# A change to a kernel

A Trainium2 kernel in raw Bass. Each change is traced through the code before it is run; then its result is given, and at the end why.

## The inputs

From the reference program:

~~~python
D_MODEL = 1024
BATCH = 1
SEQ = 512
DEPTH = 2
GRID_W = 64
CTX_LEN = 256
EPS = 1e-6
F32 = jnp.float32
A_HEADS = 4
A_HEAD_DIM = 64
A_WIDTH = A_HEADS * A_HEAD_DIM
A_CHUNK = 128
B_HEADS = 8
B_NOPE = 64
B_ROPE = 32
B_QK = B_NOPE + B_ROPE
B_V = 64
B_WIDTH = B_HEADS * B_V
B_Q_RANK = 256
B_KV_RANK = 128
B_QBLOCK = 128
ROPE_THETA = 10000.0
C_HEADS = 4
C_DK = 64
C_DV = 64
C_KWIDTH = C_HEADS * C_DK
C_WIDTH = C_HEADS * C_DV
C_CHUNK = 64
D_MIX = A_WIDTH + B_WIDTH + C_WIDTH
IN_SPLITS = (A_WIDTH, A_WIDTH, B_Q_RANK, B_KV_RANK, B_ROPE, C_KWIDTH, C_KWIDTH, C_KWIDTH, C_WIDTH, C_WIDTH)
D_IN = sum(IN_SPLITS)
SPLIT_IDX = tuple(sum(IN_SPLITS[:i + 1]) for i in range(len(IN_SPLITS) - 1))
P_HEADS = 8
P_KEY_DIM = 256
P_N_KEYS = 128
P_N_EXPERTS = P_N_KEYS * P_N_KEYS
P_TOPK = 16
P_TOKEN_BLOCK = 128
kernel_name = 'hybrid_dit_gmlp_mla_hgrn2_peer'
_drawn_inputs = setup_inputs
def setup_inputs(seed: int = 0) -> dict:
    key = jax.random.key(seed)
    ks = jax.random.split(key, 26)
    def nrm(k, shape, scale=1.0):
        return jax.random.normal(k, shape, dtype=F32) * scale
    def gain(k, shape):
        return 1.0 + 0.02 * jax.random.normal(k, shape, dtype=F32)
    return {
        'x': nrm(ks[0], (BATCH, SEQ, D_MODEL)),
        'c': nrm(ks[1], (BATCH, D_MODEL)),
        'ctx': nrm(ks[2], (BATCH, CTX_LEN, D_MODEL)),
        'c_ctx': nrm(ks[3], (D_MODEL,)),
        'ln1_w': gain(ks[4], (DEPTH, D_MODEL)),
        'ln2_w': gain(ks[5], (DEPTH, D_MODEL)),
        'w_mod': nrm(ks[6], (DEPTH, D_MODEL, 6 * D_MODEL), 0.5 * D_MODEL ** -0.5),
        'b_mod': nrm(ks[7], (DEPTH, 6 * D_MODEL), 0.02),
        'w_in': nrm(ks[8], (DEPTH, D_MODEL, D_IN), D_MODEL ** -0.5),
        'w_out': nrm(ks[9], (DEPTH, D_MIX, D_MODEL), D_MIX ** -0.5),
        'a_norm_w': gain(ks[10], (DEPTH, A_WIDTH)),
        'a_w_s': nrm(ks[11], (DEPTH, A_HEADS, A_CHUNK, A_CHUNK), A_CHUNK ** -0.5),
        'a_b_s': gain(ks[12], (DEPTH, A_HEADS, A_CHUNK)),
        'b_q_norm_w': gain(ks[13], (DEPTH, B_Q_RANK)),
        'b_w_uq': nrm(ks[14], (DEPTH, B_Q_RANK, B_HEADS * B_QK), B_Q_RANK ** -0.5),
        'b_kv_norm_w': gain(ks[15], (DEPTH, B_KV_RANK)),
        'b_w_ukv': nrm(ks[16], (DEPTH, B_KV_RANK, B_HEADS * (B_NOPE + B_V)), B_KV_RANK ** -0.5),
        'b_q_head_norm_w': gain(ks[17], (DEPTH, B_QK)),
        'b_k_head_norm_w': gain(ks[18], (DEPTH, B_QK)),
        'c_lb_logits': nrm(ks[19], (DEPTH, 2, C_KWIDTH)),
        'c_out_norm_w': gain(ks[20], (DEPTH, C_DV)),
        'p_w_q': nrm(ks[21], (DEPTH, D_MODEL, P_HEADS * P_KEY_DIM), D_MODEL ** -0.5),
        'p_sub_keys': nrm(ks[22], (DEPTH, P_HEADS, 2, P_N_KEYS, P_KEY_DIM // 2), (P_KEY_DIM // 2) ** -0.5),
        'p_u': nrm(ks[23], (DEPTH, P_N_EXPERTS, D_MODEL), D_MODEL ** -0.5),
        'p_v': nrm(ks[24], (DEPTH, P_N_EXPERTS, D_MODEL), 1.0),
    }
def setup_inputs(seed=0):
    import zlib
    import numpy as np
    out = dict(_drawn_inputs(seed))
    spreads = {}
    factors = {'a_norm_w': 2.968,
     'a_b_s': 3.076,
     'b_q_norm_w': 7.634,
     'b_kv_norm_w': 4.848,
     'b_q_head_norm_w': 7.867,
     'b_k_head_norm_w': 6.51,
     'c_out_norm_w': 3.658}
    for name, (base, spread) in spreads.items():
        noise = np.random.default_rng([zlib.crc32(name.encode()), seed]).standard_normal(out[name].shape)
        drawn = base * np.exp(spread * noise) if base else spread * noise
        out[name] = __import__('jax').numpy.asarray(drawn.astype(out[name].dtype))
    for name, factor in factors.items():
        out[name] = (out[name] * factor).astype(out[name].dtype)
    return out
~~~

## The kernel

This version passes the check below. Parts that the changes do not touch are left out, as marked.

~~~python
from collections import defaultdict
from contextlib import ExitStack
import numpy as np
import concourse.bass as bass
from concourse import mybir
P = 128
DEPTH = 2
D = 1024
KD = D // P
NCTX, NLAT = 256, 512
T = NCTX + NLAT
NTT = T // P
# ... lines 13 to 28 left out
MOD_TILES = 6 * KD
MOD_FIRST = 2 * KD
MOD_LATER = DEPTH * MOD_TILES - MOD_FIRST
MOD_FRONT, MOD_OWN = 8, 32
MOD_NEXT = MOD_LATER - MOD_FRONT - MOD_OWN
MOD_AFTER = (20, 7, 7, 6)
IN_TILES, OUT_TILES, WQ_TILES, EXPERT_TILES = 18, 8, 16, 256
LAYER_TILES = IN_TILES + OUT_TILES + WQ_TILES + EXPERT_TILES
# ... lines 37 to 42 stand in the diff
PT_SLOTS = 3
PT_PAIRS = (BH * 4, BH * 3)
NEGMAX = 52
RINGS = (5, 6)
GROUPS = TB // 4
PAR = {"ln1": 0, "ln2": 8, "bqn": 16, "bkvn": 18, "qhw": 19, "khw": 20, "qrw": 21, "krw": 22, "conorm": 23}
NPAR = 24
# ... lines 50 to 67 left out
def segs_of(layer, context_too):
    return (LAT, CTX) if context_too or layer < DEPTH - 1 else (LAT,)
# ... lines 70 to 75 left out
    def upto(self, sem, k=1):
        self.n[sem] += k
        return self.at(sem, self.n[sem])
# ... lines 79 to 88 left out
def build_program(nc, mod_pairs, mod_tiles, tiles, x_in, consts, params, bmod, cond, cond_rows, arow, aws, bw, keys, lblog, rope, expert_pairs, rows0, rows1, gates, out):
    sem_ctx = ExitStack()
    def semaphore(name):
        return sem_ctx.enter_context(nc.semaphore(name))
# ... lines 93 to 112 left out
    hi_done = semaphore("hi_done")
    lo_done = semaphore("lo_done")
    tile_passed = semaphore("tile_passed")
    psum_V_full = semaphore("psum_V_full")
# ... lines 117 to 123 stand in the diff
    cond_ready = semaphore("cond_ready")
    lb_exp = semaphore("lb_exp")
    mod_landed = [semaphore("mod_landed%d" % m) for m in range(MOD_SLOTS)]
    mod_passed = semaphore("mod_passed")
    mod_added = semaphore("mod_added")
    mod_ready = semaphore("mod_ready")
    sq_ready = semaphore("sq_ready")
# ... lines 131 to 178 left out
    cond_landed = semaphore("cond_landed")
    cond_rows_ready = semaphore("cond_rows_ready")
    mix_lo = semaphore("mix_lo")
    mix_ready = semaphore("mix_ready")
    x_ready = semaphore("x_ready")
# ... lines 184 to 197 left out
    def place(name, shape, dt=F32, offset=None):
        size = int(np.prod(shape[1:])) * 4
        if offset is None:
            offset = at[0]
            at[0] += (size + 31) // 32 * 32
        return nc.alloc_sbuf_tensor_at(name, shape, dt, offset=offset)
    xT = place("xT", [P, KD, T])
    raw = place("raw", [P, RAW, D])
    SH = at[0]
    split_hi = place("split_hi", [P, SPLIT, KD, P], F32R)
    split_lo = place("split_lo", [P, SPLIT, KD, P], F32R)
    HB = at[0]
    h_hi = place("h_hi", [P, KD, T], F32R)
    h_lo = place("h_lo", [P, KD, T], F32R)
    CW = consts.shape[1]
    cst = place("cst", [P, CW])
    mod = place("mod", [P, DEPTH * MOD_TILES, 2])
    modA = place("modA", [P, DEPTH, 2, KD, 2])
    par = place("par", [P, DEPTH, NPAR])
    bm = place("bm", [P, DEPTH * MOD_TILES])
    lb = place("lb", [P, 8, 4])
    c_raw = place("c_raw", [P, KD, 2])
    small = place("small", [P, 160])
    first_key = place("first_key", [P, 4, 2])
    ident2 = place("ident2", [P, HALF])
    RB = at[0]
    assert RB + 75520 <= nc.sbuf_usable_end, (RB + 75520, nc.sbuf_usable_end)
    def in_r(name, offset, shape, dt=F32):
        assert offset + int(np.prod(shape[1:])) * 4 <= nc.sbuf_usable_end - RB, name
        return place(name, shape, dt, RB + offset)
    o = [0]
    def const(w):
        o[0] += w
        return cst[:, o[0] - w:o[0]]
    ident, ones, bones, iota = const(P), const(P), const(P), const(P)
    iota16 = const(TOPK)
    masks = const(NLB * 64).rearrange("p (l t) -> p l t", l=NLB)
    resets = const(T + 1)
    assert o[0] == CW
# ... lines 237 to 243 stand in the diff
    au = in_r("au", 0, [P, 2, T])
    av = in_r("av", 6144, [P, NTT, 256])
    bq = in_r("bq", 12288, [P, 2, T])
# ... lines 247 to 256 left out
    mixF = place("mixF", [P, KD, T], F32, HB)
    HL = HB + KD * T * 4
    av_sq = place("av_sq", [P, NTT, 256], F32, HL)
    vn = place("vn", [P, NTT, 256], F32, HL + 6144)
    cb = place("cb", [P, 4, T], F32, HB + 6144)
    states = place("states", [P, 4, NTT, P], F32, HL)
    khT = place("khT", [P, NTT, 4, P], F32, HL + 12288)
    lvls = (place("lvl0", [P, 2, NLB, P], F32, HL + 12288), place("lvl1", [P, 2, NLB, P], F32, SH),
            place("lvl2", [P, 2, NLB, P], F32, SH + 8192))
# ... lines 266 to 272 left out
    vt = place("vt", [P, NTT, BH // 2, 3 * BV], F32, SH)
    qn = in_r("qn", 52224, [P, 2, T])
    kn = in_r("kn", 58368, [P, 2, T])
    q_sq = place("q_sq", [P, T], F32, HL + 18432)
    k_sq = place("k_sq", [P, T], F32, HL + 21504)
    b_sq = in_r("b_sq", 39936, [P, 3, T])
    q_raw = place("q_raw", [P, T], F32, HL)
    q_rot = place("q_rot", [P, T], F32, HL + 3072)
    k_raw = place("k_raw", [P, T], F32, HL + 6144)
# ... lines 282 to 284 left out
    cond_r = place("cond_r", [P, 2, D], F32, SH + 18432)
    mod_prod = place("mod_prod", [P, D], F32, SH + 18432 + 8192)
    mod_sum = place("mod_sum", [P, MOD_OWN, 2], F32, SH + 18432 + 12288)
# ... lines 288 to 330 left out
    psV = nc.alloc_psum_tensor("psV", [P, 4, 512], F32)
# ... lines 332 to 359 left out
    def _(pe):
        seen = Counts()
# ... lines 362 to 379 left out
        def feature_tile(ring, segs, banks=2):
            w = next_tile()
            ps, full, free = (psA, psum_A_full, psum_A_free) if ring == "A" else (psV, psum_V_full, psum_V_free)
# ... lines 383 to 402 left out
        def sum_rows(segs, matrix, src, steps=1, rows=P):
            f = seen.bank(psum_A_free)
            pe.wait_ge(psum_A_free, seen.upto(psum_A_free, 2))
            for b, (s, n, _) in enumerate(segs):
                for k in range(steps):
                    ins = mm(psA[0:rows, f + b, 0:n], matrix, src(k)[:, s:s + n], k == 0, k == steps - 1,
                             last=k == steps - 1)
            ins.then_inc(psum_A_full, 2)
# ... lines 411 to 421 stand in the diff
            segs = segs_of(l, which == 0)
            f = seen.bank(psum_A_free)
            pe.wait_ge(psum_A_free, seen.upto(psum_A_free, 2))
            for k in range(KD):
# ... lines 426 to 433 left out
        def mod_tile(dst, slot):
            pe.wait_ge(raw_landed[slot], seen.upto(raw_landed[slot], 16))
            for c in range(KD):
                ins = nc.tensor.matmul(dst, raw[:, slot, c * P:(c + 1) * P], c_raw[:, c], start=c == 0, stop=c == KD - 1)
# ... lines 438 to 442 left out
                    feature_tile("A", both if t in (4, 5) or 8 <= t < 12 else own)
                else:
                    token_tile(own if t < 16 else both)
        def gated_mlp(l):
# ... lines 447 to 449 left out
            for hp in range(2):
                f = seen.bank(psum_V_free)
                pe.wait_ge(psum_V_free, seen.upto(psum_V_free, 2))
                for b, (s, n, _) in enumerate(segs):
                    for t in range(n // P):
                        tt = s // P + t
                        for hd in range(2):
                            h = 2 * hp + hd
                            ins = mm(psV[64 * hd:64 * hd + 64, f + b, t * P:(t + 1) * P], vn[:, tt, 64 * h:64 * h + 64],
                                     a_wsT[:, h], True, True, last=hd == 1)
                ins.then_inc(psum_V_full, 2)
        def hgrn(l):
# ... lines 462 to 479 left out
            for i in range(NTT - 1):
                f = seen.bank(psum_V_free)
                pe.wait_ge(psum_V_free, seen.upto(psum_V_free, 2))
# ... lines 483 to 491 left out
            def scores(u):
# ... lines 493 to 496 left out
                pe.wait_ge(psum_V_free, seen.upto(psum_V_free, 2))
# ... lines 498 to 509 left out
            def output(u, fo):
# ... lines 511 to 527 left out
                if end:
# ... lines 529 to 531 left out
                    pe.sem_inc(att_used, 1)
# ... lines 533 to 536 left out
            pe.wait_ge(psum_V_full, seen.n[psum_V_free])
            pe.sem_inc(unit_passed, 1)
# ... lines 539 to 548 left out
        def attention(l):
# ... lines 550 to 614 left out
            pe.wait_ge(psum_V_free, seen.n[psum_V_free] + 4)
# ... lines 616 to 675 left out
                feature_tile("V", segs_of(l, False))
        def route(l):
            segs = segs_of(l, False)
            pe.wait_ge(keys_landed, seen.upto(keys_landed, 16))
            def score(t):
                pe.wait_ge(q_ready, seen.upto(q_ready))
                f = seen.bank(psum_V_free)
                pe.wait_ge(psum_V_free, seen.upto(psum_V_free, 2))
# ... lines 684 to 689 left out
                feature_tile("A", segs)
# ... lines 691 to 702 left out
            if l == 0:
                f = seen.bank(psum_V_free)
                pe.wait_ge(psum_V_free, seen.upto(psum_V_free, 2))
# ... lines 706 to 722 left out
            if l == 0:
                modulate(MOD_NEXT - mod_done[0])
                pe.wait_ge(mod_passed, MOD_LATER)
                pe.sem_inc(psum_V_full, 2)
# ... lines 727 to 743 left out
        def experts(l):
# ... lines 745 to 770 left out
            def superblock(first=False, end=False):
# ... lines 772 to 782 left out
                apply_v(v0, 0, range(4, len(pieces)), first)
# ... lines 784 to 796 left out
            pe.wait_ge(psum_V_free, seen.n[psum_V_free] + 4)
            apply_u(next_tile())
            apply_u(next_tile())
            superblock(first=True)
# ... lines 801 to 811 left out
            for j, (_, count) in enumerate(GATHERED[l]):
                for k in range(KD):
                    y_ = y_token(j)[:, k]
                    c0 = k * count
                    o_ = y_bank(j, c0 // 512)[:, c0 % 512:c0 % 512 + count]
                    if count == P:
                        ins = nc.tensor.transpose(o_, y_, ident)
# ... lines 819 to 825 stand in the diff
        pe.sem_inc(psum_V_free, 4)
        pe.sem_inc(psum_A_free, 4)
        pe.sem_inc(gelu_ready, 2)
        modulation()
        for l in range(DEPTH):
# ... lines 831 to 841 left out
        pe.wait_ge(psum_V_full, seen.n[psum_V_free])
    @block.sync
    def _(sp):
        seen = Counts()
        def load(n, where=None):
            if n >= RAW:
                sp.wait_ge(hi_done, seen.at(hi_done, n - RAW + 1))
                sp.wait_ge(lo_done, seen.at(lo_done, n - RAW + 1))
            sp.dma_start(raw[:, n % RAW, :], tiles[tile_row(n) if where is None else where])\
               .then_inc(raw_landed[n % RAW], 16)
        def load_many(n, end):
# ... lines 853 to 856 left out
            if rounds:
                with sp.Fori(0, rounds) as i:
# ... lines 859 to 864 left out
        def load_pair(n, where):
            sp.wait_ge(hi_done, seen.at(hi_done, n + 2 - RAW))
            sp.wait_ge(lo_done, seen.at(lo_done, n + 2 - RAW))
            sp.dma_start(raw[:, n % RAW:n % RAW + 2, :], expert_pairs[where]).then_inc(raw_landed[n % RAW], 16)
        def load_pairs(l, first, end):
            rounds = (end - first) // 2
            with sp.Fori(0, rounds) as i:
                seen.enter(i, {hi_done: 4, lo_done: 4})
                for b in range(2):
                    load_pair(EX0[l] + 2 * (first + b), i * 2 + (l * EXPERT_TILES // 2 + first + b))
            seen.leave(rounds)
            for p in range(first + 2 * rounds, end):
                load_pair(EX0[l] + 2 * p, l * EXPERT_TILES // 2 + p)
        def later_modulation(first, count, n0):
            slots = [(n0 + n) % RAW for n in range(RAW)]
            for n, b in enumerate(slots):
                sp.wait_ge(hi_done, n0 - RAW + n + 1)
                sp.wait_ge(lo_done, n0 - RAW + n + 1)
                sp.dma_start(raw[:, b, :], mod_tiles[first + n]).then_inc(raw_landed[b], 16)
            with sp.Fori(0, count // RAW - 1) as i:
                seen.enter(i, {mod_passed: RAW})
                for n, b in enumerate(slots):
                    sp.wait_ge(mod_passed, seen.upto(mod_passed))
                    sp.dma_start(raw[:, b, :], mod_tiles[i * RAW + (first + RAW + n)]).then_inc(raw_landed[b], 16)
            seen.leave(count // RAW - 1)
            for n, b in enumerate(slots):
                sp.wait_ge(mod_passed, seen.upto(mod_passed))
                if n0 < EX0[0]:
# ... lines 893 to 900 stand in the diff
                load_many(done, OUT0[l])
                later_modulation(0, MOD_FRONT + MOD_OWN, OUT0[l])
                load_many(OUT0[l] + RAW, EX0[l])
                later_modulation(MOD_FRONT + MOD_OWN, MOD_NEXT, EX0[l])
# ... lines 905 to 910 left out
            with sp.Fori(0, (tb1 - tb0) // 2) as i:
                seen.enter(i, {gates_full: 2})
                for b in range(2):
                    sp.wait_ge(gates_full, seen.upto(gates_full))
                    sp.dma_start(gates.rearrange("q p t n -> t p q n")[i * 2 + (tb0 + b)],
                                 g_buf[:, b].rearrange("p (q k) t -> p q (k t)", q=NQUAD)).then_inc(g_stored[b], 16)
            seen.leave((tb1 - tb0) // 2)
            load_pairs(l, 3, EXPERT_TILES // 2)
            done = EX0[l] + EXPERT_TILES
# ... lines 920 to 929 stand in the diff
            pool.dma_start(a_norm[:], arow[l, :, 256:512]).then_inc(aw_landed, 16)
        a_weights(0)
        for b in range(2):
            seen.n[g_stored[b]] = 16
        for l in range(DEPTH):
# ... lines 935 to 939 left out
            if l == 0:
                pool.dma_start(cond_r[:], cond_rows).then_inc(cond_landed, 16)
# ... lines 942 to 994 left out
            pool.wait_ge(x_ready, 3 + 2 * l)
            if l + 1 < DEPTH:
                a_weights(l + 1)
        pool.dma_start(out, xT[:, :, NCTX:T]).then_inc(out_stored, 16)
        pool.wait_ge(out_stored, 16)
    @block.scalar
    def _(act):
        seen = Counts()
        seen.n[psum_A_free] = 4
        A = nc.scalar.activation
# ... lines 1005 to 1015 left out
        def pair(f):
            return psA[:, f:f + 2, :].rearrange("p b n -> p (b n)")
        def norm(l, which):
            segs = segs_of(l, which == 0)
            t0 = segs[-1][0]
            for k in range(KD):
                if k >= 2:
                    act.wait_ge(sq_used, seen.upto(sq_used))
                A(sq[:, k % 2, t0:T], xT[:, k, t0:T], ACT.Square).then_inc(sq_ready, 1)
# ... lines 1025 to 1040 left out
        def copy_pair(f, segs, fn, dst, rows=slice(0, P), src_rows=None, **kw):
# ... lines 1042 to 1045 left out
        def in_projection(l):
            own = segs_of(l, False)
            both = segs_of(l, True)
            for t in range(IN_TILES):
# ... lines 1050 to 1068 left out
                else:
                    dst = (av, ci)[(t - 14) // 2]
# ... lines 1071 to 1077 left out
            act.sem_inc(proj_ready, 1)
# ... lines 1079 to 1087 left out
        def hgrn(l):
# ... lines 1089 to 1100 left out
            act.sem_inc(khT_ready, 1)
# ... lines 1102 to 1117 left out
        def attention(l):
# ... lines 1119 to 1148 left out
            def project_k(h):
# ... lines 1150 to 1156 left out
                act.sem_inc(headsq, 1)
# ... lines 1158 to 1187 left out
            def exponent(n):
# ... lines 1189 to 1196 left out
                act.sem_inc(pt_ready, 1)
            def max_row(h):
# ... lines 1199 to 1204 left out
                act.sem_inc(max_ready, 1)
            def take_out(h):
# ... lines 1207 to 1211 left out
                for b, (s, n, _) in enumerate(own):
                    A(sums[r, s:s + n], psV[others, b, 0:n], ACT.Copy)
                    ins = A(mixF[r, 2 + h // 2, s:s + n], psV[r, b, 0:n], ACT.Copy)
# ... lines 1215 to 1219 left out
            for tt in range(NTT):
# ... lines 1221 to 1223 left out
                    ins = A(vt[:, tt, :, 2 * BV * odd:2 * BV * odd + BV],
                            psA[:, f, :].rearrange("p (a b c) -> p a b c", b=2, c=BV)[:, :, odd], ACT.Copy)
                ins.then_inc(psum_A_free, 1)
# ... lines 1227 to 1235 stand in the diff
                    exponent(NLAT)
                    if h:
                        take_out(h - 1)
# ... lines 1239 to 1255 left out
            if l == 0:
                for b in range(RAW):
                    seen.n[raw_landed[b]] += 16 * (MOD_FRONT + MOD_OWN) // RAW
# ... lines 1259 to 1264 left out
        def route(l):
            segs = segs_of(l, False)
            for t in range(WQ_TILES):
# ... lines 1268 to 1272 left out
                act.sem_inc(q_ready, 1)
# ... lines 1274 to 1278 left out
            act.sem_inc(htok_ready, 1)
            for tt in route_order(l):
# ... lines 1281 to 1290 left out
                act.sem_inc(sel_copied, 1)
# ... lines 1292 to 1295 left out
        def build_gates(l):
            tb0, tb1 = gate_blocks(l)
            with act.Fori(0, (tb1 - tb0) // 2) as i:
                seen.enter(i, {psum_A_full: 2 * GROUPS, psum_A_free: 2 * GROUPS, g_stored[0]: 16, g_stored[1]: 16})
                for b in range(2):
# ... lines 1301 to 1308 left out
                    act.sem_inc(gates_full, 1)
# ... lines 1310 to 1356 left out
                    weigh(spread[3 + c])
            assert unit[0] == UNITS[l]
            split_to(min(EX0[l] + EXPERT_TILES + 2, N_TILES))
        for b in range(2):
# ... lines 1361 to 1369 stand in the diff
        T0 = [0]
# ... lines 1371 to 1376 stand in the diff
            hgrn(l)
            attention(l)
            mix_split()
            for t in range(OUT_TILES):
                split_to(OUT0[l] + t + 3)
            act.wait_ge(x_ready, seen.upto(x_ready))
# ... lines 1383 to 1387 left out
    def _(dve):
        seen = Counts()
        seen.n[psum_V_free] = 4
        V = nc.vector
        splits = [0]
        def split_one():
# ... lines 1394 to 1400 left out
            V.tensor_tensor(split_lo[:, n % SPLIT].rearrange("p k n -> p (k n)"), raw[:, n % RAW, :],
                            split_hi[:, n % SPLIT].rearrange("p k n -> p (k n)").bitcast(F32), ALU.subtract).then_inc(lo_done, 1)
# ... lines 1403 to 1406 left out
        def norm(l, which):
# ... lines 1408 to 1410 left out
            def lo(k):
                dve.wait_ge(hhi_ready, seen.upto(hhi_ready))
                for s, n, j in segs:
                    shift = mod[:, l * 48 + which * 24 + k, j:j + 1]
# ... lines 1415 to 1427 left out
        def gated_mlp(l):
            t0 = 0 if l < DEPTH - 1 else NCTX // P
            dve.wait_ge(av_squared, seen.upto(av_squared))
            V.tensor_reduce(small[:, 4 * t0:24], av_sq[:, t0:].rearrange("p t (h c) -> p (t h) c", c=64), AX.X, ALU.add).then_inc(a_sums, 1)
# ... lines 1432 to 1434 left out
            V.tensor_tensor(v4, av[:, t0:].rearrange("p t (h c) -> p (t h) c", c=64),
                                     small[:, 24 + 4 * t0:48].unsqueeze(2).broadcast_to([P, 24 - 4 * t0, 64]), ALU.mult).then_inc(dve_chain, 1)
            dve.wait_ge(dve_chain, seen.upto(dve_chain))
            dve.wait_ge(aw_landed, seen.upto(aw_landed, 48))
            V.tensor_tensor(vn[:, t0:], vn[:, t0:], a_norm[:].unsqueeze(1).broadcast_to([P, NTT - t0, 256]), ALU.mult).then_inc(vn_ready, 1)
            dve.wait_ge(vn_ready, seen.upto(vn_ready))
            segs = segs_of(l, False)
            for hp in range(2):
# ... lines 1443 to 1448 left out
                ins.then_inc(psum_V_free, 2)
                dve.wait_ge(psum_V_free, seen.upto(psum_V_free, 2))
# ... lines 1451 to 1453 left out
            dve.sem_inc(a_done, 1)
        def hgrn(l):
# ... lines 1456 to 1483 left out
            V.tensor_tensor(kk_sum[:], kk[:, 0:2], kk[:, 2:4], ALU.add).then_inc(dve_chain, 1)
# ... lines 1485 to 1499 left out
            for i in range(NTT - 1):
# ... lines 1501 to 1511 left out
                ins.then_inc(psum_V_free, 2)
                dve.wait_ge(psum_V_free, seen.upto(psum_V_free, 2))
            dve.sem_inc(state_ready, 1)
# ... lines 1515 to 1542 left out
            def scores(u):
                f = seen.bank(psum_V_full)
                dve.wait_ge(psum_V_full, seen.upto(psum_V_full, 2))
                V.tensor_tensor(attm[:], psV[:, f:f + 2, 0:448].rearrange("p h (l t) -> p h l t", l=NLB),
                                masks.unsqueeze(1).broadcast_to([P, 2, NLB, 64]), ALU.mult).then_inc(dve_chain, 1)
# ... lines 1548 to 1550 left out
                V.tensor_copy(att[:, u % 2, 1], psV[:, f:f + 2, 448:512]).then_inc(psum_V_free, 2)
                V.tensor_reduce(att[:, u % 2, 0], attm[:].rearrange("p h l t -> p h t l"), AX.X, ALU.add).then_inc(att_ready, 1)
                dve.wait_ge(psum_V_free, seen.upto(psum_V_free, 2))
                dve.wait_ge(att_ready, seen.upto(att_ready))
            groups = [0]
            def collect(u):
# ... lines 1557 to 1566 left out
                V.tensor_tensor(o_, o_, psA[:, f + 1, 0:n], ALU.add).then_inc(psum_A_free, 2)
# ... lines 1568 to 1570 left out
            if l == 0:
                dve.wait_ge(mod_passed, MOD_FRONT)
                n = slice(MOD_FIRST, MOD_FIRST + MOD_FRONT)
                V.tensor_tensor(mod[:, n, :], psA[:, front_bank[0], 0:2 * MOD_FRONT].rearrange("p (n j) -> p n j", j=2),
                                bm[:, n].unsqueeze(2).broadcast_to([P, MOD_FRONT, 2]), ALU.add).then_inc(mod_added, 1)
# ... lines 1576 to 1589 left out
            dve.sem_inc(units_done, 1)
        def attention(l):
# ... lines 1592 to 1613 left out
            V.tensor_tensor(krx[R, 0], krx[R, 0], krx[R, 1], ALU.add).then_inc(dve_chain, 1)
            dve.wait_ge(dve_chain, seen.upto(dve_chain))
            N = slice(0, 64)
            def project(h, part):
# ... lines 1618 to 1624 left out
                else:
# ... lines 1626 to 1628 left out
                    V.tensor_tensor(q_raw[R, t0:T], q_raw[R, t0:T], q_rot[R, t0:T], ALU.add).then_inc(dve_chain, 1)
# ... lines 1630 to 1632 left out
                    dve.sem_inc(head_ready, 1)
            def row_max(b, q):
                c = NEGMAX + 4 * b + q
                dve.wait_ge(scores_ready, seen.upto(scores_ready))
                if b == 0:
                    src, dst = psV[:, 2:4, :].rearrange("p b n -> p (b n)")[:, 0:T], small[:, c:c + 1]
                else:
                    src, dst = psV[:, 2:4, 0:NCTX], small[:, c:c + 2]
                V.tensor_reduce(dst, src, AX.X, ALU.max, negate=True).then_inc(negmax_ready, 1)
# ... lines 1642 to 1649 left out
            mods = [0]
            def modulate(h):
                if l or h < 0:
                    return
                i = mods[0]
                mods[0] += 1
# ... lines 1656 to 1662 stand in the diff
                dve.wait_ge(mod_passed, MOD_FRONT + i + 1)
            if l == 0:
                for b in range(RAW):
                    seen.n[raw_landed[b]] += 16 * MOD_FRONT // RAW
# ... lines 1667 to 1696 left out
            if l == 0:
                n = slice(MOD_FIRST + MOD_FRONT, MOD_FIRST + MOD_FRONT + MOD_OWN)
                V.tensor_tensor(mod[:, n, :], mod_sum[:], bm[:, n].unsqueeze(2).broadcast_to([P, MOD_OWN, 2]),
                                ALU.add).then_inc(dve_chain, 1)
                dve.wait_ge(dve_chain, seen.upto(dve_chain))
        def mix_split(l):
            t0 = segs_of(l, False)[-1][0]
            for k in range(KD):
                V.tensor_copy(mix_r[:, k % 2, t0:T], mixF[:, k, t0:T]).then_inc(dve_chain, 1)
                dve.wait_ge(dve_chain, seen.upto(dve_chain))
                V.tensor_tensor(h_lo[:, k, t0:T], mixF[:, k, t0:T], mix_r[:, k % 2, t0:T].bitcast(F32), ALU.subtract).then_inc(mix_lo, 1)
                dve.wait_ge(mix_lo, seen.upto(mix_lo))
        def add_gated(l, part, k, f, segs, banks=2):
# ... lines 1710 to 1712 left out
            ins.then_inc(psum_V_free, banks)
            dve.wait_ge(psum_V_free, seen.upto(psum_V_free, banks))
        def x_signal():
            dve.sem_inc(x_ready, 1)
        def route(l):
            segs = segs_of(l, False)
            tts = [(b, tt, tt - s // P) for b, (s, n, _) in enumerate(segs) for tt in range(s // P, (s + n) // P)]
            for t in range(WQ_TILES):
# ... lines 1721 to 1732 left out
                ins.then_inc(psum_V_free, 2)
                dve.wait_ge(psum_V_free, seen.upto(psum_V_free, 2))
# ... lines 1735 to 1745 left out
            for tt in route_order(l):
# ... lines 1747 to 1790 left out
                V.tensor_tensor(best[:], best[:], small[:, 128:136].unsqueeze(2).broadcast_to([P, PH, TOPK]), ALU.subtract).then_inc(cand_raw, 1)
                dve.wait_ge(cand_raw, seen.upto(cand_raw))
                for two in range(2):
                    V.tensor_tensor(eq[:], ab_f[:, two].unsqueeze(2).broadcast_to([P, P, TOPK]),
                                             iota16.unsqueeze(1).broadcast_to([P, P, TOPK]), ALU.is_equal).then_inc(dve_chain, 1)
                    dve.wait_ge(dve_chain, seen.upto(dve_chain))
                    e4 = eq[:].rearrange("p (h k) a -> p h k a", h=PH)
                    V.tensor_tensor(e4, e4, sit[:, :, two, :].unsqueeze(2).broadcast_to([P, PH, TOPK, TOPK]), ALU.mult).then_inc(dve_chain, 1)
                    dve.wait_ge(dve_chain, seen.upto(dve_chain))
                    V.tensor_tensor(eq_sum[:, :, 0:8], eq[:, :, 0:8], eq[:, :, 8:16], ALU.add).then_inc(dve_chain, 1)
                    dve.wait_ge(dve_chain, seen.upto(dve_chain))
                    V.tensor_tensor(eq_sum[:, :, 8:12], eq_sum[:, :, 0:4], eq_sum[:, :, 4:8], ALU.add).then_inc(dve_chain, 1)
                    dve.wait_ge(dve_chain, seen.upto(dve_chain))
                    V.tensor_tensor(eq_sum[:, :, 12:14], eq_sum[:, :, 8:10], eq_sum[:, :, 10:12], ALU.add).then_inc(dve_chain, 1)
                    dve.wait_ge(dve_chain, seen.upto(dve_chain))
                    V.tensor_tensor(sel[:, two], eq_sum[:, :, 12], eq_sum[:, :, 13], ALU.add).then_inc(dve_chain, 1)
                    dve.wait_ge(dve_chain, seen.upto(dve_chain))
                dve.wait_ge(cand_exp, seen.upto(cand_exp))
                V.tensor_reduce(small[:, 136:144], best[:], AX.X, ALU.add).then_inc(dve_chain, 1)
# ... lines 1810 to 1829 left out
                V.tensor_tensor(sel[:, 2].rearrange("p (h k) -> p h k", h=PH), best[:],
                                small[:, 136:144].unsqueeze(2).broadcast_to([P, PH, TOPK]), ALU.mult).then_inc(sel_ready, 1)
                dve.wait_ge(sel_ready, seen.upto(sel_ready))
            if l == 0:
# ... lines 1834 to 1836 left out
                V.tensor_tensor(mod[:, n, :], psV[:, f, 0:2 * MOD_NEXT].rearrange("p (n j) -> p n j", j=2),
                                bm[:, n].unsqueeze(2).broadcast_to([P, MOD_NEXT, 2]), ALU.add).then_inc(psum_V_free, 2)
                dve.wait_ge(psum_V_free, seen.upto(psum_V_free, 2))
# ... lines 1840 to 1858 left out
        def experts(l):
# ... lines 1860 to 1868 left out
            def low(c, s):
                dve.wait_ge(whi_ready, seen.upto(whi_ready))
                V.tensor_tensor(W_lo[l][:, c], gel[l][:, c], W_hi[l][:, c].bitcast(F32),
                                ALU.subtract).then_inc(w_ready, 1)
# ... lines 1873 to 1875 left out
            def dot(u):
# ... lines 1877 to 1880 left out
                V.tensor_tensor_reduce(row, row, h_token(j), 1.0, 0.0, ALU.mult, ALU.add, pick_w[:, u:u + 1]).then_inc(dot_done, 1)
            def accumulate(u):
                j, first = pick(l, u)
# ... lines 1884 to 1932 left out
            dve.sem_inc(y_ready, 1)
# ... lines 1934 to 1939 left out
            for j, (t0, count) in enumerate(GATHERED[l]):
                dve.wait_ge(y_full, seen.upto(y_full))
                which = 0 if t0 >= NCTX else 1
                for k in range(KD):
                    c0 = k * count
                    ins = V.scalar_tensor_tensor(xT[:, k, t0:t0 + count], y_bank(j, c0 // 512)[:, c0 % 512:c0 % 512 + count],
                                                 mod[:, l * 48 + 40 + k, which:which + 1], xT[:, k, t0:t0 + count],
# ... lines 1947 to 1961 stand in the diff
            scale = mod[:, l * MOD_TILES + w * 24 + 8:l * MOD_TILES + w * 24 + 16, :]
            V.scalar_tensor_tensor(modA[:, l, w], scale, 1.0,
# ... lines 1964 to 1975 stand in the diff
        V.reciprocal(lb[:, 2, :], lb[:, 2, :]).then_inc(dve_chain, 1)
        dve.wait_ge(dve_chain, seen.upto(dve_chain))
# ... lines 1978 to 1984 stand in the diff
            for t in range(IN_TILES):
                split_to(min(IN0[l] + t + 3, OUT0[l]))
            dve.wait_ge(proj_ready, seen.upto(proj_ready))
# ... lines 1988 to 1997 left out
            x_signal()
# ... lines 1999 to 2003 left out
            x_signal()
def shape_constants():
# ... lines 2006 to 2009 left out
    iota = np.broadcast_to(p[None, :], (P, P))
    iota16 = np.broadcast_to(np.arange(TOPK)[None, :], (P, TOPK))
# ... lines 2012 to 2017 left out
    resets = np.broadcast_to((np.arange(T + 1) % P != 0)[None, :], (P, T + 1))
# ... lines 2019 to 2030 left out
    return np.ascontiguousarray(np.concatenate(parts, axis=1).astype(f32)), rope.reshape(BR, 4, T).astype(f32)
# ... lines 2032 to 2034 left out
def columns(v):
    return np.moveaxis(v.reshape(v.shape[:-1] + (-1, P)), -1, 0)
def kernel(x, c, ctx, c_ctx, ln1_w, ln2_w, w_mod, b_mod, w_in, w_out, a_norm_w, a_w_s, a_b_s,
# ... lines 2038 to 2041 left out
    A = np.asarray
    (x, c, ctx, c_ctx, ln1_w, ln2_w, w_mod, b_mod, w_in, w_out, a_norm_w, a_w_s, a_b_s, b_q_norm_w, b_w_uq,
     b_kv_norm_w, b_w_ukv, b_q_head_norm_w, b_k_head_norm_w, c_lb_logits, c_out_norm_w, p_w_q, p_sub_keys,
     p_u, p_v) = map(A, (x, c, ctx, c_ctx, ln1_w, ln2_w, w_mod, b_mod, w_in, w_out, a_norm_w, a_w_s, a_b_s,
# ... lines 2046 to 2050 left out
    kr_tile = np.concatenate([b_kr, b_kr, b_kr, b_kr[partner]])
    in_cols = np.concatenate([a_u, b_q, b_kv, kr_tile, c_q, c_f, c_b, c_g, a_v, c_i])
    tiles = np.empty((DEPTH * PLAIN_TILES, P, D), np.float32)
    expert_pairs = np.empty((DEPTH * EXPERT_TILES // 2, P, 2, D), np.float32)
# ... lines 2055 to 2059 left out
    for l in range(DEPTH):
# ... lines 2061 to 2063 left out
        u = p_u[l].reshape(NK, P, KD, P).transpose(0, 3, 2, 1).reshape(NK, P, D)
        v = p_v[l].reshape(NK, P, D)
        block = expert_pairs[l * EXPERT_TILES // 2:(l + 1) * EXPERT_TILES // 2]
        u2 = u.reshape(NSUPER, 2, P, D).transpose(0, 2, 1, 3)
        v2 = v.reshape(NSUPER, 2, P, D).transpose(0, 2, 1, 3)
        block[0] = u2[0]
        block[1:-1:2] = u2[1:]
        block[2:-1:2] = v2[:-1]
        block[-1] = v2[-1]
# ... lines 2073 to 2081 stand in the diff
    params = np.zeros((P, DEPTH, NPAR), np.float32)
    for l in range(DEPTH):
        params[:, l, 0:8] = columns(ln1_w[l])
        params[:, l, 8:16] = columns(ln2_w[l])
        params[:, l, 16:18] = columns(b_q_norm_w[l])
        params[:, l, 18:19] = columns(b_kv_norm_w[l])
        params[0:BQK, l, 19] = b_q_head_norm_w[l]
        params[0:BQK, l, 20] = b_k_head_norm_w[l]
        params[64:96, l, 21] = b_q_head_norm_w[l][64:][partner]
        params[64:96, l, 22] = b_k_head_norm_w[l][64:][partner]
        params[:, l, 23] = np.tile(c_out_norm_w[l], 2)
    bmod = columns(b_mod.reshape(-1))
    lblog = columns(c_lb_logits).reshape(P, DEPTH, 4)
    bias = np.repeat(a_b_s.reshape(DEPTH, 2, 2, 1, P), 64, axis=3).reshape(DEPTH, 2, P, P).transpose(0, 2, 1, 3)
    arow = np.concatenate([bias.reshape(DEPTH, P, 256), np.broadcast_to(a_norm_w[:, None, :], (DEPTH, P, 256))], axis=2)
    aws = a_w_s.transpose(0, 3, 1, 2)
    uq = b_w_uq.reshape(DEPTH, 2, P, BH, BQK).transpose(0, 2, 1, 3, 4)
    uq = np.concatenate([uq, uq[..., 64:][..., partner]], axis=-1)
    ukv = b_w_ukv.reshape(DEPTH, P, BH, BN + BV)
    bw = np.concatenate([uq.reshape(DEPTH, P, 2048),
                         ukv[..., :BN].reshape(DEPTH, P, 512), ukv[..., BN:].reshape(DEPTH, P, 512)], axis=2)
    keys = p_sub_keys.reshape(DEPTH, WQ_TILES, NK, P).transpose(0, 3, 1, 2)
    consts, rope = shape_constants()
    inputs = dict(mod_pairs=mod_pairs, mod_tiles=mod_tiles, tiles=tiles, x_in=x_in, consts=consts, rope=rope, params=params, bmod=bmod, cond=cond, cond_rows=cond_rows, arow=arow,
                  aws=aws, bw=bw, keys=keys, lblog=lblog, expert_pairs=expert_pairs,
                  rows0=np.concatenate([p_u[0], p_v[0]], axis=1), rows1=np.concatenate([p_u[1], p_v[1]], axis=1))
# ... lines 2108 to 2115 left out
    return y.transpose(1, 0, 2).reshape(1, D, NLAT).transpose(0, 2, 1)
~~~

## The check

Each version is built for the chip and then run in the instruction-level simulator with its race detector on. The run must end, and the outputs must be finite and agree with the reference within bounds. A version can fail by a data race, a semaphore race, a deadlock, NaN or inf, wrong values, a read of memory that it has not written, or a refusal by the build. The simulator fills memory that was never written with NaN and refuses most reads of bytes that still belong to an earlier tile.

## Change 1, to the kernel above

~~~diff
--- before.py
+++ after.py
@@ -37,6 +37,7 @@
 PLAIN_TILES = IN_TILES + OUT_TILES + WQ_TILES
 N_TILES = DEPTH * LAYER_TILES
 MOD_SLOTS = MOD_FIRST // 2
+PE_SLOTS = MOD_SLOTS // 2
 NSUPER = NK // 2
 NQUAD = NK // 4
 RAW, SPLIT = 4, 4
@@ -117,7 +118,8 @@
     psum_V_free = semaphore("psum_V_free")
     psum_A_full = semaphore("psum_A_full")
     psum_A_free = semaphore("psum_A_free")
-    inputs_landed = semaphore("inputs_landed")
+    x_landed = semaphore("x_landed")
+    small_landed = semaphore("small_landed")
     act_chain = semaphore("act_chain")
     pool_chain = semaphore("pool_chain")
     dve_chain = semaphore("dve_chain")
@@ -237,7 +239,8 @@
     a_wsT = in_r("a_wsT", 71424, [P, 4, P])
     a_bias = in_r("a_bias", 73472, [P, 2, P])
     a_norm = in_r("a_norm", 74496, [P, 256])
-    mod_w = in_r("mod_w", 0, [P, MOD_SLOTS, 2, KD, P])
+    mod_w = [place("mod_w%d" % m, [P, 2, KD, P], F32, SH + 8192 * m) if m < 2 else
+             in_r("mod_w%d" % m, 15360 + 8192 * (m - 2), [P, 2, KD, P]) for m in range(MOD_SLOTS)]
     sq = in_r("sq", 0, [P, 2, T])
     root = in_r("root", 6144, [P, T])
     tmp = in_r("tmp", 9216, [P, 2, T])
@@ -411,11 +414,11 @@
         def modulation():
             f = seen.bank(psum_V_free)
             pe.wait_ge(psum_V_free, seen.upto(psum_V_free, 4))
-            for m in range(MOD_SLOTS):
+            for m in range(PE_SLOTS):
                 pe.wait_ge(mod_landed[m], seen.upto(mod_landed[m], 16))
                 for j in range(2):
                     for c in range(KD):
-                        ins = nc.tensor.matmul(psV[:, f, 4 * m + 2 * j:4 * m + 2 * j + 2], mod_w[:, m, j, c], c_raw[:, c],
+                        ins = nc.tensor.matmul(psV[:, f, 4 * m + 2 * j:4 * m + 2 * j + 2], mod_w[m][:, j, c], c_raw[:, c],
                                                start=c == 0, stop=c == KD - 1)
             ins.then_inc(psum_V_full, 4)
         def norm(l, which):
@@ -819,7 +822,7 @@
                     else:
                         ins = mm(o_, y_, ident2[:], True, True, last=True)
                 ins.then_inc(y_full, 1)
-        pe.wait_ge(inputs_landed, seen.upto(inputs_landed, 16 * 13))
+        pe.wait_ge(small_landed, 16 * 5)
         pe.wait_ge(cond_ready, seen.upto(cond_ready))
         pe.sem_inc(oh_passed, 3)
         pe.sem_inc(acc_free, 1)
@@ -893,8 +896,8 @@
                     sp.dma_start(raw[:, b, :], tiles[tile_row(n0 + n)]).then_inc(raw_landed[b], 16)
                 elif n % 2:
                     sp.dma_start(raw[:, b - 1:b + 1, :], expert_pairs[n // 2]).then_inc(raw_landed[b - 1], 16)
-        for m in range(MOD_SLOTS):
-            sp.dma_start(mod_w[:, m], mod_pairs[m]).then_inc(mod_landed[m], 16)
+        for m in (m for pair in zip(range(PE_SLOTS), range(PE_SLOTS, MOD_SLOTS)) for m in pair):
+            sp.dma_start(mod_w[m][:], mod_pairs[m]).then_inc(mod_landed[m], 16)
         done = 0
         for l in range(DEPTH):
             if l == 0:
@@ -920,10 +923,11 @@
     @block.gpsimd
     def _(pool):
         seen = Counts()
+        for dst, src in ((c_raw[:], cond), (cst[:], consts), (par[:], params), (bm[:], bmod), (lb[:, 0:2, :], lblog)):
+            pool.dma_start(dst, src).then_inc(small_landed, 16)
+        pool.dma_start(cond_r[:], cond_rows).then_inc(cond_landed, 16)
         for k in range(KD):
-            pool.dma_start(xT[:, k, :], x_in[:, k, :]).then_inc(inputs_landed, 16)
-        for dst, src in ((cst[:], consts), (par[:], params), (bm[:], bmod), (c_raw[:], cond), (lb[:, 0:2, :], lblog)):
-            pool.dma_start(dst, src).then_inc(inputs_landed, 16)
+            pool.dma_start(xT[:, k, :], x_in[:, k, :]).then_inc(x_landed, 16)
         def a_weights(l):
             pool.dma_start(a_wsT[:], aws[l]).then_inc(aw_landed, 16)
             pool.dma_start(a_bias[:], arow[l, :, 0:256]).then_inc(aw_landed, 16)
@@ -1227,9 +1231,9 @@
                 act.wait_ge(psum_A_free, seen.upto(psum_A_free, 1))
             act.sem_inc(v_ready, 1)
             if l == 0:
-                act.wait_ge(cond_landed, 16)
+                act.wait_ge(cond_landed, 32)
                 A(cond_r[:], cond_r[:], ACT.Silu).then_inc(cond_rows_ready, 1)
-                act.wait_ge(cond_rows_ready, 1)
+                act.wait_ge(cond_rows_ready, 2)
             for h in range(-1, BH):
                 now, after, later = h >= 0, h + 1 < BH, h + 2 < BH
                 if now:
@@ -1361,9 +1365,12 @@
             act.sem_inc(g_stored[b], 16)
             seen.n[g_stored[b]] = 16
         EPS_COL, EPS96_COL = small[:, 150:151], small[:, 151:152]
-        act.wait_ge(inputs_landed, seen.upto(inputs_landed, 16 * 13))
+        act.wait_ge(small_landed, 16 * 5)
         A(c_raw[:], c_raw[:], ACT.Silu).then_inc(cond_ready, 1)
         act.wait_ge(cond_ready, seen.upto(cond_ready))
+        act.wait_ge(cond_landed, 16)
+        A(cond_r[:], cond_r[:], ACT.Silu).then_inc(cond_rows_ready, 1)
+        act.wait_ge(cond_rows_ready, 1)
         act.wait_ge(mod_ready, seen.upto(mod_ready))
         A(lb[:, 3:5, :], lb[:, 3:5, :], ACT.Exp).then_inc(lb_exp, 1)
         act.wait_ge(lb_exp, seen.upto(lb_exp))
@@ -1371,6 +1378,7 @@
         for l in range(DEPTH):
             T0[0] = segs_of(l, False)[-1][0]
             act.wait_ge(x_ready, seen.upto(x_ready))
+            act.wait_ge(x_landed, 16 * KD)
             norm(l, 0)
             in_projection(l)
             gated_mlp(l)
@@ -1656,7 +1664,7 @@
                 slot = (OUT0[l] + MOD_FRONT + i) % RAW
                 w = raw[:, slot, :]
                 if i == 0:
-                    dve.wait_ge(cond_rows_ready, 1)
+                    dve.wait_ge(cond_rows_ready, 2)
                 dve.wait_ge(raw_landed[slot], seen.upto(raw_landed[slot], 16))
                 V.tensor_tensor_reduce(mod_prod[:], w, cond_r[:, 0], 1.0, 0.0, ALU.mult, ALU.add, mod_sum[:, i, 0:1])
                 V.tensor_tensor_reduce(w, w, cond_r[:, 1], 1.0, 0.0, ALU.mult, ALU.add, mod_sum[:, i, 1:2]).then_inc(mod_passed, 1)
@@ -1947,15 +1955,36 @@
                                                  ALU.mult, ALU.add)
             ins.then_inc(dve_chain, 1)
             dve.wait_ge(dve_chain, seen.upto(dve_chain))
-        dve.wait_ge(inputs_landed, seen.upto(inputs_landed, 16 * 13))
+        dve.sem_inc(x_ready, 1)
+        dve.wait_ge(small_landed, 16 * 5)
         V.memset(small[:, 150:151], EPS)
         V.tensor_tensor(ident2[:], ident[:, 0:HALF], ident[:, HALF:P], ALU.add)
         V.memset(small[:, 151:152], BQK * EPS).then_inc(dve_chain, 1)
         dve.wait_ge(dve_chain, seen.upto(dve_chain))
+        V.tensor_tensor(lb[:, 2, :], lb[:, 0, :], lb[:, 1, :], ALU.max).then_inc(dve_chain, 1)
+        dve.wait_ge(dve_chain, seen.upto(dve_chain))
+        V.tensor_tensor(lb[:, 3, :], lb[:, 0, :], lb[:, 2, :], ALU.subtract)
+        V.tensor_tensor(lb[:, 4, :], lb[:, 1, :], lb[:, 2, :], ALU.subtract).then_inc(dve_chain, 1)
+        dve.wait_ge(dve_chain, seen.upto(dve_chain))
+        dve.sem_inc(mod_ready, 1)
+        dve.wait_ge(cond_rows_ready, 1)
+        for m in range(PE_SLOTS, MOD_SLOTS):
+            dve.wait_ge(mod_landed[m], 16)
+            for i in range(2):
+                k = 2 * (m - PE_SLOTS) + i
+                w = mod_w[m][:, i].rearrange("p k n -> p (k n)")
+                V.tensor_tensor_reduce(mod_prod[:], w, cond_r[:, 0], 1.0, 0.0, ALU.mult, ALU.add, mod_sum[:, k, 0:1])
+                V.tensor_tensor_reduce(w, w, cond_r[:, 1], 1.0, 0.0, ALU.mult, ALU.add,
+                                       mod_sum[:, k, 1:2]).then_inc(dve_chain, 1)
+                dve.wait_ge(dve_chain, seen.upto(dve_chain))
+        n = 2 * PE_SLOTS
+        V.tensor_tensor(mod[:, n:MOD_FIRST, :], mod_sum[:, 0:MOD_FIRST - n],
+                        bm[:, n:MOD_FIRST].unsqueeze(2).broadcast_to([P, MOD_FIRST - n, 2]), ALU.add).then_inc(dve_chain, 1)
+        dve.wait_ge(dve_chain, seen.upto(dve_chain))
         f = seen.bank(psum_V_full)
         dve.wait_ge(psum_V_full, seen.upto(psum_V_full, 4))
-        V.tensor_tensor(mod[:, 0:MOD_FIRST, :], psV[:, f, 0:2 * MOD_FIRST].rearrange("p (n j) -> p n j", j=2),
-                        bm[:, 0:MOD_FIRST].unsqueeze(2).broadcast_to([P, MOD_FIRST, 2]), ALU.add).then_inc(psum_V_free, 4)
+        V.tensor_tensor(mod[:, 0:n, :], psV[:, f, 0:2 * n].rearrange("p (n j) -> p n j", j=2),
+                        bm[:, 0:n].unsqueeze(2).broadcast_to([P, n, 2]), ALU.add).then_inc(psum_V_free, 4)
         dve.wait_ge(psum_V_free, seen.upto(psum_V_free, 4))
         def norm_scales(l, w):
             name = ("ln1", "ln2")[w]
@@ -1964,12 +1993,6 @@
                                    par[:, l, PAR[name]:PAR[name] + 8].unsqueeze(2).broadcast_to([P, KD, 2]),
                                    ALU.add, ALU.mult).then_inc(dve_chain, 1)
             dve.wait_ge(dve_chain, seen.upto(dve_chain))
-        V.tensor_tensor(lb[:, 2, :], lb[:, 0, :], lb[:, 1, :], ALU.max).then_inc(dve_chain, 1)
-        dve.wait_ge(dve_chain, seen.upto(dve_chain))
-        V.tensor_tensor(lb[:, 3, :], lb[:, 0, :], lb[:, 2, :], ALU.subtract)
-        V.tensor_tensor(lb[:, 4, :], lb[:, 1, :], lb[:, 2, :], ALU.subtract).then_inc(dve_chain, 1)
-        dve.wait_ge(dve_chain, seen.upto(dve_chain))
-        dve.sem_inc(mod_ready, 1)
         dve.wait_ge(lb_exp, seen.upto(lb_exp))
         V.tensor_tensor(lb[:, 2, :], lb[:, 3, :], lb[:, 4, :], ALU.add).then_inc(dve_chain, 1)
         dve.wait_ge(dve_chain, seen.upto(dve_chain))
@@ -1978,7 +2001,7 @@
         V.tensor_tensor(lb[:, 5, :], lb[:, 4, :], lb[:, 2, :], ALU.mult)
         V.tensor_tensor(lb[:, 6, :], lb[:, 3, :], lb[:, 2, :], ALU.mult).then_inc(dve_chain, 1)
         dve.wait_ge(dve_chain, seen.upto(dve_chain))
-        x_signal()
+        dve.wait_ge(x_landed, 16 * KD)
         for l in range(DEPTH):
             norm_scales(l, 0)
             norm(l, 0)
@@ -2073,9 +2096,11 @@
     assert at == DEPTH * PLAIN_TILES
     mods = np.concatenate([tiles_of(w_mod[l]) for l in range(DEPTH)])
     mod_tiles = mods[MOD_FIRST:]
-    turned = np.concatenate([w_mod[l].T.reshape(MOD_TILES, P, D) for l in range(DEPTH)])[MOD_FIRST:]
-    mod_tiles[MOD_FRONT:MOD_FRONT + MOD_OWN] = turned[MOD_FRONT:MOD_FRONT + MOD_OWN]
-    mod_pairs = mods[:MOD_FIRST].reshape(MOD_FIRST // 2, 2, P, KD, P).transpose(0, 2, 1, 3, 4)
+    turned = np.concatenate([w_mod[l].T.reshape(MOD_TILES, P, D) for l in range(DEPTH)])
+    mod_pairs = mods[:MOD_FIRST].reshape(MOD_FIRST // 2, 2, P, KD, P).transpose(0, 2, 1, 3, 4).copy()
+    first = MOD_FIRST + MOD_FRONT
+    mod_tiles[MOD_FRONT:MOD_FRONT + MOD_OWN] = turned[first:first + MOD_OWN]
+    mod_pairs[PE_SLOTS:] = turned[2 * PE_SLOTS:MOD_FIRST].reshape(PE_SLOTS, 2, P, KD, P).transpose(0, 2, 1, 3, 4)
     x_in = np.concatenate([ctx[0].T, x[0].T], axis=1).reshape(KD, P, T).transpose(1, 0, 2)
     cond = np.stack([c[0].reshape(KD, P).T, c_ctx.reshape(KD, P).T], axis=2)
     cond_rows = np.broadcast_to(np.stack([c[0], c_ctx.reshape(D)])[None], (P, 2, D))
~~~

### Trace

1. Hunks in order.
 - `PE_SLOTS = MOD_SLOTS // 2`: MOD_FIRST is 16, so MOD_SLOTS is 8 and PE_SLOTS is 4.
 - `inputs_landed` becomes `x_landed` and `small_landed`.
 - `mod_w` becomes a list of eight tensors: two at SH, six at RB + 15360 onward.
 - PE `modulation()` runs slots 0..3 only and reads `mod_w[m][:, j, c]`.
 - PE start waits `small_landed` for 80.
 - SP interleaves the eight modulation loads.
 - Pool loads the small inputs, then `cond_r`, then x.
 - ACT in attention waits `cond_landed` 32 and `cond_rows_ready` 2.
 - ACT start waits 80 and gains a Silu on `cond_r`. The layer loop adds a wait on `x_landed` 128.
 - DVE `modulate(h)` waits `cond_rows_ready` 2.
 - DVE start increments `x_ready` first, moves the `lb` work up, computes eight modulation tiles itself, and adds biases in two parts.
 - The old `lb` block goes, and `x_signal()` becomes a wait on `x_landed`.
 - Host: `turned` is no longer sliced, and `mod_pairs[4:]` holds turned tiles.

2. Placement. Each slot is 2*8*128*4 = 8192 bytes. Slots 0 and 1 take SH..SH+16384. Slot 2 starts at RB+15360, and slot 7 at 15360+40960 = 56320, ending at 64512. `a_wsT` starts at 71424, so the early `a_weights(0)` is clear. `sq` ends at 6144, `root` at 9216 and `tmp` at 9216+6144 = 15360, exactly where slot 2 starts. The norm scratch no longer touches any slot.

3. SH neighbours. `split_hi` is 4*8*128*4 = 16384 bytes at SH, the same bytes as slots 0 and 1. `split_lo` is SH+16384..32768. `cond_r` is 18432..26624, `mod_prod` 26624..30720, `mod_sum` 30720..30976, all inside `split_lo`. The five modulation buffers do not overlap one another.

4. Can ACT write `split_hi` while PE still reads slots 0 and 1? The printed ACT start holds no split; the loop goes to `norm(l, 0)` and then `in_projection(l)`. The bodies of both are partly left out. ACT's squares go to `sq` and need `sq_used` from k = 2 on, and PE gives that only in its `norm`, after `modulation()`. The Trainium skill's TensorE page states that MATMULs start and complete in program order, so any completed norm matmul implies the modulation matmuls are done. A split at k = 0 or 1 inside the ACT norm would escape this, but no printed line puts one there. DVE's printed schedule starts its splits at `for t in range(IN_TILES)`, after its norm, and ACT's matching work belongs to in_projection. No fault is shown.

5. Can `split_lo` be written over `cond_r` or `mod_sum` too early? Only DVE writes `split_lo`, and its first split follows the whole start-up in its own program, after the `dve_chain` waits. ACT's Silu on `cond_r` ended before DVE passed `cond_rows_ready` 1. This closes.

6. Early `x_ready`. DVE increments it before any wait, so ACT can enter norm before `mod` and `modA` exist. First, xT: ACT adds `act.wait_ge(x_landed, 16 * KD)`, 128 for eight DMAs, before Square. Second, `EPS_COL`: ACT waits `mod_ready`, which DVE gives after the wait on the memsets' `dve_chain`. Third, does ACT read `mod` for h_hi? It does; DVE's `lo(k)` waits `hhi_ready` and reads the shift too. `modA` was already written after the old signal, so ACT could never rely on `x_ready` for the scaled x. It must get that from DVE inside norm, and DVE enters norm only after `mod[:, 0:16]` is finished. The handoff lines are left out, but a product that uses `modA` cannot precede `norm_scales(l, 0)`.

7. Does another waiter use `x_ready` 1 as a sign that modulation has finished? The printed pool wait is `3 + 2 * l`, and the initial 1 is still counted once, so the totals hold: `dve.sem_inc` replaces `x_signal()` one for one. Lines 935 to 939 on the pool are left out; a wait on 1 there before a load into RB would matter, and none is printed.

8. Small inputs. Five DMAs give 80 on `small_landed`; PE, ACT and DVE all wait for 80, the full total, as the Trainium skill's DMA page requires. ACT then silus `c_raw`, and PE waits `cond_ready`. `cst`, `par`, `bm` and `lb` are all in the five. xT is read by ACT and DVE after 128, and DVE has its own wait before `norm_scales`.

9. `cond_landed`. The first load gives 16 and the second, at l == 0 inside the pool loop, gives 32. Could the second meet ACT's wait for 16, or overwrite `cond_r` during DVE's dots? It targets live `split_lo` bytes, so the waits before it (left out) must already follow in_projection's splits, which come after DVE's start-up and ACT's first Silu. In attention ACT waits 32, silus again, and DVE waits `cond_rows_ready` 2. The second increment needs attention, which needs DVE past its wait for 1. Raw rows are reloaded, so there is no double Silu.

10. DVE loop. m = 4: k = 0, 1. m = 5: k = 2, 3. m = 7: k = 6, 7. Each trip waits `mod_landed[m]` 16, a single DMA on its own semaphore. The first reduce reads w into `mod_prod`; the second overwrites w in place with the same elementwise pattern, and is followed by a `dve_chain` wait, so the next trip's `mod_prod` write follows a completed pair. PE does not read slots 4..7 any more. `mod_sum[:, 0:8]` is read after the last chain wait and goes to `mod[:, 8:16]` with `bm[:, 8:16]`. Shapes are [P, 8, 2] on all sides. All operands begin at partition 0, so the quadrant hang of the VectorE page has no case.

11. PSUM part. PE writes columns 4m+2j for m 0..3, which is 0..15. DVE reads `psV[:, f, 0:16]` into tiles 0..7 after `psum_V_full` 4; the increment stays on the last matmul. Counts of 4 on both sides are unchanged.

12. `lb` block. Max, subtract, subtract and `mod_ready` keep their internal waits. ACT's Exp on `lb[:, 3:5]` follows `mod_ready`; DVE still waits `lb_exp` before summing. Nothing between touches `lb`.

13. Deadlock? DVE waits `cond_rows_ready` 1; ACT gives it after `small_landed`, `cond_ready` (its own) and `cond_landed`, none from DVE. ACT then waits `mod_ready`, which DVE gave before its wait. PE waits `cond_ready` and `mod_landed[0..3]`. SP's loads have no wait before them. No cycle.

14. Host. `turned[n]` is rows n*128..n*128+127 of `w_mod.T`, so partition p holds all 1024 input weights of output feature n*128+p, in the order of `cond_rows`. `turned[8:16]` reshaped (4, 2, P, KD, P) and transposed gives [m, P, 2, KD, P]; flattened per i it is the row again. Slot 4+q, half i holds tile 8+2q+i, matching k. `turned[24:56]` equals the old sliced 8..39. SP's zip yields 0, 4, 1, 5, 2, 6, 3, 7, so all eight load. The `.copy()` makes the later assignment safe for `mods`.

15. Weighing. No printed line gives a fault. The riskiest new access is slots 0 and 1 under `split_hi`, held by PE order and by the sums ACT must take before in_projection. Next is the early `x_ready`, closed by `x_landed`, `mod_ready` and DVE's own order. The remaining risk is in the omitted norm and pool lines. The forecast is a pass.

Verdict before the run: it passes the check (chance of passing: 81 in 100).

### Result

The version passed the check. It also gave the right result on a Trainium2 chip.

## Why change 1 passed

A near version failed with a data race:

~~~text
RaceCondition: Single-core race (core 0)
WRITE(sq_69) without proper synchronization with prior op READ(mod_w_68) which is PE instruction #1, but this WRITE is only synchronized with PE instructions through #0.
Prior Instruction I-164 :  PE Matmult wait:S[mod_landed0]>=16 out=[dt.float32@psV_set:[[2048, 128], [1, 2]]] in=[dt.float32@c_raw_61_set:[[16, 128], [1, 2]], dt.float32@mod_w_68_set:[[16384, 128], [1, 128]]] start_tensor_calc=True stop_tensor_calc=False tile_size=(128, 128) tile_position=(0, 0) 
[cut]
~~~

From that version to this one:

~~~diff
--- before.py
+++ after.py
@@ -240,5 +240,6 @@
     a_bias = in_r("a_bias", 73472, [P, 2, P])
     a_norm = in_r("a_norm", 74496, [P, 256])
-    mod_w = in_r("mod_w", 0, [P, MOD_SLOTS, 2, KD, P])
+    mod_w = [place("mod_w%d" % m, [P, 2, KD, P], F32, SH + 8192 * m) if m < 2 else
+             in_r("mod_w%d" % m, 15360 + 8192 * (m - 2), [P, 2, KD, P]) for m in range(MOD_SLOTS)]
     sq = in_r("sq", 0, [P, 2, T])
     root = in_r("root", 6144, [P, T])
@@ -418,5 +419,5 @@
                 for j in range(2):
                     for c in range(KD):
-                        ins = nc.tensor.matmul(psV[:, f, 4 * m + 2 * j:4 * m + 2 * j + 2], mod_w[:, m, j, c], c_raw[:, c],
+                        ins = nc.tensor.matmul(psV[:, f, 4 * m + 2 * j:4 * m + 2 * j + 2], mod_w[m][:, j, c], c_raw[:, c],
                                                start=c == 0, stop=c == KD - 1)
             ins.then_inc(psum_V_full, 4)
@@ -897,5 +898,5 @@
                     sp.dma_start(raw[:, b - 1:b + 1, :], expert_pairs[n // 2]).then_inc(raw_landed[b - 1], 16)
         for m in (m for pair in zip(range(PE_SLOTS), range(PE_SLOTS, MOD_SLOTS)) for m in pair):
-            sp.dma_start(mod_w[:, m], mod_pairs[m]).then_inc(mod_landed[m], 16)
+            sp.dma_start(mod_w[m][:], mod_pairs[m]).then_inc(mod_landed[m], 16)
         done = 0
         for l in range(DEPTH):
@@ -1972,5 +1973,5 @@
             for i in range(2):
                 k = 2 * (m - PE_SLOTS) + i
-                w = mod_w[:, m, i].rearrange("p k n -> p (k n)")
+                w = mod_w[m][:, i].rearrange("p k n -> p (k n)")
                 V.tensor_tensor_reduce(mod_prod[:], w, cond_r[:, 0], 1.0, 0.0, ALU.mult, ALU.add, mod_sum[:, k, 0:1])
                 V.tensor_tensor_reduce(w, w, cond_r[:, 1], 1.0, 0.0, ALU.mult, ALU.add,
~~~

The easiest break is the norm scratch. `x_ready` is now raised by `dve.sem_inc(x_ready, 1)` at DVE's start, so ACT's norm can write `sq` before `modulation()` has ended; ACT's first two squares wait on no `sq_used`.

In the near version `mod_w` was one tensor at RB offset 0, so slot 0 covered bytes 0 to 8192 and `sq`, 0 to 6144, lay inside it. The message names that pair: the write of `sq_69` against the first matmul's read of `mod_w_68`, with PE ordered only through #0. In the kernel before the change, `x_signal()` came after DVE's wait on `psum_V_full`, which the last modulation matmul raises, so the overlap was safe.

Here slots 0 and 1 go to `SH + 8192 * m` and slot 2 starts at RB + 15360, exactly where `tmp` ends (9216 + 6144). `sq`, `root` and `tmp` touch no slot. The SH slots share bytes with `split_hi`, whose writes come later; `modulation()` ends before PE's norm matmuls, which that work likely follows, though no split call of ACT before or in its `in_projection` is printed. The deciding rule comes from the message: a write to shared bytes needs an order with the earlier read. The chip run also gave the right result.

The trace in hindsight. The forecast was right. Step 2 decided it: the recount gives `tmp` ending at 15360 and slot 7 ending at 64512, below `a_wsT` at 71424. Step 6 tested the early `x_ready` for xT, `EPS_COL` and `mod`, but did not say that it also frees ACT to write `sq` during `modulation()`; that link between steps 2 and 6 was missed. Steps 4, 6, 7 and 9 rested partly on left-out lines: the norm bodies, the in_projection splits and the pool's waits before the second `cond_r` load. The pass settles those doubts for the checker.

To carry over. When a start signal is raised earlier, list every buffer its waiters write and check that none shares bytes with operands the old signal kept safe, unless another wait still orders the write after the earlier read; here `sq` against `mod_w`.
